# A change to a kernel

A Trainium2 kernel in Tile. Each change is traced through the code before it is run; then its result is given, and at the end why.

## The inputs

From the reference program:

~~~python
D_MODEL = 1024
BATCH = 1
SEQ = 1024
DEPTH = 2
HEAD_DIM = 64
A_HEADS = 6
A_NOPE = 64
A_ROPE = 32
A_V = 64
Q_LORA = 768
KV_LORA = 256
ROPE_THETA = 10000.0
B_HEADS = 6
DILATED_PATTERNS = ((128, 1), (512, 4), (2048, 16))
C_HEADS = 4
IDX_HEADS = 8
IDX_DIM = 64
TOPK_MAX = 256
Q_BLOCK = 128
A_WIDTH = A_HEADS * A_V
B_WIDTH = B_HEADS * HEAD_DIM
C_WIDTH = C_HEADS * HEAD_DIM
MIX_WIDTH = A_WIDTH + B_WIDTH + C_WIDTH
N_ALIBI = B_HEADS + C_HEADS
SPLIT_SIZES = (Q_LORA, KV_LORA, A_ROPE,
               B_WIDTH, B_WIDTH, B_WIDTH,
               C_WIDTH, C_WIDTH, C_WIDTH,
               IDX_HEADS * IDX_DIM, IDX_DIM, IDX_HEADS,
               MIX_WIDTH)
IN_WIDTH = sum(SPLIT_SIZES)
SPLIT_POINTS = [int(v) for v in np.cumsum(SPLIT_SIZES)[:-1]]
ALPHA = (2 * DEPTH) ** 0.25
BETA = (8 * DEPTH) ** -0.25
kernel_name = "hybrid_mla_dilated_dsa_deepnorm"
F32 = jnp.float32
_drawn_inputs = setup_inputs
def setup_inputs(seed: int = 0) -> dict:
    key = jax.random.key(seed)
    ks = jax.random.split(key, 14)
    nrm = jax.random.normal
    return {
        "x": nrm(ks[0], (BATCH, SEQ, D_MODEL), F32),
        "c": nrm(ks[1], (BATCH, D_MODEL), F32),
        "w_ada": nrm(ks[2], (DEPTH, D_MODEL, 3 * D_MODEL), F32) * (0.1 * D_MODEL ** -0.5),
        "b_ada": nrm(ks[3], (DEPTH, 3 * D_MODEL), F32) * 0.02,
        "w_in": nrm(ks[4], (DEPTH, D_MODEL, IN_WIDTH), F32) * D_MODEL ** -0.5,
        "q_norm_g": 1.0 + 0.02 * nrm(ks[5], (DEPTH, Q_LORA), F32),
        "kv_norm_g": 1.0 + 0.02 * nrm(ks[6], (DEPTH, KV_LORA), F32),
        "w_uq": nrm(ks[7], (DEPTH, Q_LORA, A_HEADS * (A_NOPE + A_ROPE)), F32) * Q_LORA ** -0.5,
        "w_uk": nrm(ks[8], (DEPTH, KV_LORA, A_HEADS * A_NOPE), F32) * KV_LORA ** -0.5,
        "w_uv": nrm(ks[9], (DEPTH, KV_LORA, A_HEADS * A_V), F32) * KV_LORA ** -0.5,
        "w_out": nrm(ks[10], (DEPTH, MIX_WIDTH, D_MODEL), F32) * (BETA * MIX_WIDTH ** -0.5),
        "ln_g": 1.0 + 0.02 * nrm(ks[11], (DEPTH, D_MODEL), F32),
        "ln_b": 0.02 * nrm(ks[12], (DEPTH, D_MODEL), F32),
    }
def setup_inputs(seed=0):
    import zlib
    import numpy as np
    out = dict(_drawn_inputs(seed))
    spreads = {}
    factors = {'b_ada': 6.647, 'q_norm_g': 8.0, 'kv_norm_g': 8.0, 'w_uq': 2.985, 'w_uk': 3.328}
    for name, (base, spread) in spreads.items():
        noise = np.random.default_rng([zlib.crc32(name.encode()), seed]).standard_normal(out[name].shape)
        drawn = base * np.exp(spread * noise) if base else spread * noise
        out[name] = __import__('jax').numpy.asarray(drawn.astype(out[name].dtype))
    for name, factor in factors.items():
        out[name] = (out[name] * factor).astype(out[name].dtype)
    return out
~~~

## The kernel

This version passes the check below.

~~~python
import numpy as np
from contextlib import ExitStack
import concourse.bass as bass
import concourse.tile as tile
from concourse import mybir
from concourse._compat import with_exitstack
F32 = mybir.dt.float32
F32R = mybir.dt.float32r
BF16 = mybir.dt.bfloat16
I32 = mybir.dt.int32
AF = mybir.ActivationFunctionType
OP = mybir.AluOpType
AX = mybir.AxisListType
PSUM = bass.MemoryType.PSUM
DRAM = bass.MemoryType.DRAM
DEPTH = 2
D = 1024
S = 1024
P = 128
NB = 8
ALPHA = float((2 * DEPTH) ** 0.25)
NEG = -1.0e30
LOW = -3.0e38
IDX_LEN = [(qb + 1) * P for qb in range(2, NB)]
IDX_OFF = [sum(IDX_LEN[:i]) for i in range(len(IDX_LEN))]
IDX_TOT = sum(IDX_LEN)
NSEL = len(IDX_LEN)
SEL_ACT = (1, 2, 5)
SLOPES = [2.0 ** (-8.0 * (i + 1) / 10.0) for i in range(10)]
DEBUG = None
def pieces(n):
    if n <= 512:
        return [(0, n)]
    w = -(-n // 256) * P
    return [(0, w), (w, n - w)]
class Ring:
    def __init__(self, tiles):
        self.tiles, self.n = list(tiles), 0
    def next(self):
        t = self.tiles[self.n % len(self.tiles)]
        self.n += 1
        return t
@with_exitstack
def trunk(ctx: ExitStack, tc: tile.TileContext, a, out):
    nc = tc.nc
    pe, act, dve, pool, sp = nc.tensor, nc.scalar, nc.vector, nc.gpsimd, nc.sync
    sb = ctx.enter_context(tc.tile_pool(name="sb", bufs=1))
    small = ctx.enter_context(tc.tile_pool(name="small", bufs=3))
    ps_p = ctx.enter_context(tc.tile_pool(name="ps_p", bufs=2, space=PSUM))
    ps_s = ctx.enter_context(tc.tile_pool(name="ps_s", bufs=3, space=PSUM))
    ps_t = ctx.enter_context(tc.tile_pool(name="ps_t", bufs=2, space=PSUM))
    ps_o = ctx.enter_context(tc.tile_pool(name="ps_o", bufs=1, space=PSUM))
    dr = ctx.enter_context(tc.tile_pool(name="dr", bufs=1, space=DRAM))
    def tap(name, ap):
        if DEBUG is not None:
            DEBUG(nc, sp, name, ap)
    def mark(label):
        if DEBUG is not None:
            DEBUG.mark(nc, label)
    H = [sb.tile([P, 1024], F32R, name=f"h{i}") for i in range(16)]
    QK = Ring(sb.tile([P, 1024], F32R, name=f"qk{i}") for i in range(8))
    W = Ring(sb.tile([P, 1024], F32R, name=f"w{i}") for i in range(4))
    V = sb.tile([P, 6 * 1024], F32R, name="v")
    PT = Ring(sb.tile([P, 2, 512], F32R, name=f"pt{i}") for i in range(2))
    WR = Ring(sb.tile([P, 1024], F32, name=f"wr{i}") for i in range(2))
    PR = Ring(sb.tile([P, 512], F32, name=f"pr{i}") for i in range(6))
    BI = Ring(sb.tile([P, 1024], F32, name=f"bi{i}") for i in range(2))
    G = Ring(sb.tile([P, 1024], F32, name=f"g{i}") for i in range(2))
    RW = Ring(sb.tile([P, 512], F32, name=f"rw{i}") for i in range(2))
    acc = sb.tile([P, IDX_TOT], F32, name="acc")
    AC = [acc[:, IDX_TOT - (i + 1) * 1024:IDX_TOT - i * 1024] for i in range(4)]
    scr = sb.tile([P, 1024], mybir.dt.uint8, name="scr")
    scr8 = sb.tile([P, 1024], mybir.dt.uint8, name="scr8")
    o_ps = ps_o.tile([P, 2, 256], F32, name="O")
    ident = sb.tile([P, P], F32, name="ident")
    identb = sb.tile([P, P], BF16, name="identb")
    causb = sb.tile([P, P], BF16, name="causb")
    causf = sb.tile([P, P], F32, name="causf")
    ones = sb.tile([P, 1], F32, name="ones")
    sp.dma_start(ident, a["ident"])
    sp.dma_start(causf, a["causf"])
    dve.tensor_copy(identb, ident)
    dve.tensor_scalar(causb, causf, 0.0, NEG, OP.is_lt, OP.mult)
    dve.memset(ones, 1.0)
    mhalf = sb.tile([P, 1], F32, name="mhalf")
    dve.memset(mhalf, -0.5)
    wi = sb.tile([P, NB, 8], F32, name="wi")
    cs = sb.tile([P, 8], F32, name="cs")
    ccol = sb.tile([P, 8], F32, name="ccol")
    shift = sb.tile([P, 8], F32, name="shift")
    scale1 = sb.tile([P, 8], F32, name="scale1")
    gq = sb.tile([P, 6], F32, name="gq")
    gkv = sb.tile([P, 2], F32, name="gkv")
    scq = sb.tile([P, NB], F32, name="scq")
    cnt = sb.tile([P, NSEL], F32, name="cnt")
    cnt0 = sb.tile([P, NSEL], F32, name="cnt0")
    pas = sb.tile([P, NSEL], F32, name="pas")
    tv = sb.tile([P, NSEL], F32, name="tv")
    Xn = sb.tile([P, NSEL], I32, name="Xn")
    K1 = sb.tile([P, NSEL], I32, name="K1")
    K2 = sb.tile([P, NSEL], I32, name="K2")
    for b in range(NSEL):
        dve.memset(tv[:, b:b + 1], 255.5 if b not in SEL_ACT else 511.5 - IDX_LEN[b])
    Kb = sb.tile([P, NSEL], I32, name="Kb")
    Xb = sb.tile([P, NSEL], I32, name="Xb")
    mb = sb.tile([P, NSEL], I32, name="mb")
    thr = sb.tile([P, NSEL], I32, name="thr")
    y_d = [dr.tile([P, 1024], F32, name=f"y_d{i}") for i in range(8)]
    ga_d = [dr.tile([P, 1024], F32, name=f"ga_d{i}") for i in range(3)]
    cq_d = [dr.tile([P, 1024], F32, name=f"cq_d{i}") for i in range(8)]
    kr_d = dr.tile([32, 1024], F32, name="kr_d")
    g1_d = [dr.tile([1, 1024], F32, name=f"g1_d{i}") for i in range(DEPTH)]
    x1_d = [dr.tile([P, 1024], F32, name=f"x1_d{i}") for i in range(NB)]
    def bc(t):
        return t.bitcast(F32)
    def split_w(src, n, ring=None, lo_eng=None, raw=None):
        raw = raw if raw is not None else WR.next()
        hi, lo = (ring or W).next(), (ring or W).next()
        sp.dma_start(raw[:, :n], src)
        act.activation(hi[:, :n], raw[:, :n], AF.Copy)
        (lo_eng or pool).tensor_tensor(lo[:, :n], raw[:, :n], bc(hi[:, :n]), OP.subtract)
        return hi, lo
    def chain(ps, items):
        for i, (l, r) in enumerate(items):
            pe.matmul(ps, lhsT=l, rhs=r, start=(i == 0), stop=(i == len(items) - 1))
    def three(wh, wl, ah, al):
        return [(wh, ah), (wh, al), (wl, ah)]
    def project(wh, wl, nk, acts, evac):
        for half in range(2):
            cols = slice(half * 512, half * 512 + 512)
            ps = ps_p.tile([P, 512], F32, name="pj")
            items = []
            for k in range(nk):
                ws = slice(k * P, (k + 1) * P)
                items += three(wh[:, ws], wl[:, ws], acts[k][0][:, cols], acts[k][1][:, cols])
            chain(ps, items)
            evac(half, cols, ps)
    HA = [(H[2 * k], H[2 * k + 1]) for k in range(8)]
    def w_chunk(l, i):
        return split_w(a["wt"][l, i], 1024)
    def evac_q(Q, ps, cols, odd):
        r0, r1 = (64, 0) if odd else (0, 64)
        act.activation(Q[r0:r0 + 64, cols], ps[r0:r0 + 64], AF.Copy)
        dve.tensor_tensor(Q[r1:r1 + 64, cols], ps[r0:r0 + 64], bc(Q[r0:r0 + 64, cols]), OP.subtract)
    def evac_k(Kh, Kl, ps, cols):
        act.activation(Kh[64:128, cols], ps[64:128], AF.Copy)
        dve.tensor_tensor(Kl[64:128, cols], ps[64:128], bc(Kh[64:128, cols]), OP.subtract)
    def dup_k(Kh, Kl):
        pool.dma_start(Kh[0:64, :], Kh[64:128, :])
        pool.dma_start(Kl[0:64, :], Kl[64:128, :])
    def silu_gate(dst, ps):
        act.activation(dst, ps, AF.Tanh, scale=0.5)
        dve.scalar_tensor_tensor(dst, dst, 1.0, ps, OP.add, OP.mult)
    sp.dma_start(ccol, a["c"])
    act.activation(cs, ccol, AF.Tanh, scale=0.5)
    dve.scalar_tensor_tensor(cs, cs, 1.0, ccol, OP.add, OP.mult)
    dve.tensor_scalar(cs, cs, 0.5, None, OP.mult)
    def ada(l, t, wr, accum):
        mark("ada")
        dve.memset(accum, 0.0)
        sp.dma_start(accum[0:1, :], a["b_ada"][l, t])
        for k in range(8):
            w = wr.next()
            sp.dma_start(w, a["w_ada"][l, t, k])
            dve.scalar_tensor_tensor(accum, w, cs[:, k:k + 1], accum, OP.mult, OP.add)
    def part_sums(dst, src):
        for n in range(2):
            ps = ps_t.tile([P, 4, P], F32, name="T")
            for j in range(4):
                pe.transpose(ps[:, j, :], src[:, (4 * n + j) * P:(4 * n + j + 1) * P], ident)
            dve.tensor_reduce(dst[:, 4 * n:4 * n + 4], ps, AX.X, OP.add)
    def ada_row(l, accum):
        for n in range(2):
            ps = ps_t.tile([P, 512], F32, name="T")
            pe.matmul(ps[0:1, :], lhsT=ones, rhs=accum[:, n * 512:(n + 1) * 512], start=True, stop=True)
            act.activation(accum[0:1, n * 512:(n + 1) * 512], ps[0:1, :], AF.Identity, bias=1.0)
        sp.dma_start(g1_d[l], accum[0:1, :])
    def softmax(qb, banks, bias, scale):
        n = (qb + 1) * P
        mx = small.tile([P, 2], F32, name="mx")
        den = small.tile([P, 2], F32, name="den")
        out = []
        for i, (o, w) in enumerate(pieces(n)):
            p = PR.next()
            if bias is not None:
                c = (NB - 1 - qb) * P + o
                dve.tensor_tensor_reduce(p[:, :w], banks[i][:, :w], bias[:, c:c + w], 1.0,
                                         mx[:, 0:1] if i else LOW, OP.add, OP.max, accum_out=mx[:, i:i + 1])
            else:
                dve.tensor_scalar(p[:, :w], banks[i][:, :w], 1.0, None, OP.mult, OP.max, accum_out=mx[:, i:i + 1])
            out.append((p, o, w))
        m = mx[:, len(out) - 1:len(out)]
        if bias is not None:
            sc = scale
            dve.tensor_scalar(m, m, -scale, None, OP.mult)
        else:
            sc = scale[:, qb:qb + 1]
            if len(out) > 1:
                dve.tensor_tensor(m, m, mx[:, 0:1], OP.max)
            dve.tensor_scalar(m, m, sc, -1.0, OP.mult, OP.mult)
        for i, (p, o, w) in enumerate(out):
            act.activation(p[:, :w], p[:, :w], AF.Exp, bias=m, scale=sc, accum_out=den[:, i:i + 1])
        d = den[:, 0:1]
        if len(out) > 1:
            dve.tensor_tensor(d, d, den[:, 1:2], OP.add)
        dve.reciprocal(d, d)
        for p, o, w in out:
            pool.tensor_scalar(p[:, :w], p[:, :w], d, 0.5, OP.mult, OP.mult)
        def block(kb):
            p, o, w = out[0] if kb * P < out[0][2] else out[1]
            return p[:, kb * P - o:kb * P - o + P]
        return block
    def attend(lab, passes, vt, mask, bias, scale, y, r0):
        for g in range(NB // 2):
            p = []
            mark(f"S{lab}.{g}")
            for qb in (2 * g, 2 * g + 1):
                n = (qb + 1) * P
                banks = []
                for o, w in pieces(n):
                    ps = ps_s.tile([P, 512], F32, name="S")
                    ms = mask(qb, o, w, n)
                    tot = len(passes) + len(ms)
                    for i, (q, k) in enumerate(passes):
                        pe.matmul(ps[:, :w], lhsT=q[:, qb * P:(qb + 1) * P], rhs=k[:, o:o + w],
                                  start=(i == 0), stop=(i == tot - 1))
                    for i, (m, mo, mw) in enumerate(ms):
                        pe.matmul(ps[:, mo:mo + mw], lhsT=identb, rhs=m, start=False, stop=(i == len(ms) - 1))
                    banks.append(ps)
                p.append(softmax(qb, banks, bias, scale))
            o = o_ps[:, g % 2, :]
            mark(f"PV{lab}.{g}")
            for kp in range(g + 1):
                t = ps_t.tile([P, 512], F32, name="T")
                full = kp < g
                at = [(0, 0, 0), (0, 1, 128), (1, 1, 256)] if not full else \
                     [(0, 0, 0), (0, 1, 128), (1, 0, 256), (1, 1, 384)]
                for kk, j, c in at:
                    pe.transpose(t[:, c:c + P], p[j](2 * kp + kk), ident)
                n = len(at) * P
                pt = PT.next()
                act.activation(pt[:, 0, :n], t[:, :n], AF.Copy)
                dve.tensor_tensor(pt[:, 1, :n], t[:, :n], bc(pt[:, 0, :n]), OP.subtract)
                for kk in range(2):
                    kb = 2 * kp + kk
                    if kk == 1 and not full:
                        oc, pc = slice(128, 256), slice(256, 384)
                    else:
                        oc, pc = slice(0, 256), slice(kk * 256, kk * 256 + 256)
                    for e in range(2):
                        pe.matmul(o[:, oc], lhsT=vt(kb), rhs=pt[:, e, pc], start=(kb == 0 and e == 0),
                                  stop=(kb == 2 * g + 1 and e == 1), skip_group_check=True)
            s = small.tile([P, 256], F32, name="osum", bufs=2)
            lo = s[64 - r0:128 - r0]
            act.activation(lo, o[64:128, :], AF.Copy)
            dve.tensor_tensor(s[r0:r0 + 64], o[0:64, :], lo, OP.add)
            yc = y[r0:r0 + 64, g * 256:(g + 1) * 256]
            pool.tensor_tensor(yc, yc, s[r0:r0 + 64], OP.mult)
    def causal(qb, o, w, n):
        return [(causb, w - P, P)] if o + w == n else []
    KK, QI, BQK, CQK, GA, GB, GC, CKV, CQ = 0, 1, 5, 11, 15, 18, 21, 23, 25
    def natural(tb, wk, n0, n, k0=0):
        ps = ps_p.tile([P, 512], F32, name="pj")
        tok = slice(tb * P, (tb + 1) * P)
        items = []
        for k, (wh, wl) in enumerate(wk):
            ah, al = HA[k0 + k]
            items += [(ah[:, tok], wh), (al[:, tok], wh), (ah[:, tok], wl)]
        chain(ps[:, :n], items)
        return ps
    def evac_v(ps, tb, heads, to):
        Vv = V.rearrange("p (h t c) -> p t h c", h=6, t=NB)
        dst = Vv[:, tb, to:to + heads, :]
        src = ps[:, :heads * 64].rearrange("p (h c) -> p h c", h=heads)
        act.activation(dst[:, :, 0:64], src, AF.Copy)
        dve.tensor_tensor(dst[:, :, 64:128], src, bc(dst[:, :, 0:64]), OP.subtract)
    def vblk(h):
        return lambda kb: V[:, h * 1024 + kb * P:h * 1024 + (kb + 1) * P]
    def mod_h(src, half, k, f):
        cols = slice(half * 512, half * 512 + 512)
        dve.tensor_scalar(f, src, scale1[:, k:k + 1], shift[:, k:k + 1], OP.mult, OP.add)
        act.activation(HA[k][0][:, cols], f, AF.Copy)
        (pool if k % 2 else dve).tensor_tensor(HA[k][1][:, cols], f, bc(HA[k][0][:, cols]), OP.subtract)
    def stage_vb(l, raws=None):
        mark("VBw")
        wv = []
        for k in range(4):
            hi, lo = split_w(a["wvb"][l, k], 784, ring=QK, raw=raws and raws.next())
            for j in range(2):
                wv.append((hi[:, j * 392:(j + 1) * 392], lo[:, j * 392:(j + 1) * 392]))
        return wv
    def indexer(l, wv):
        mark("VB")
        for tb in range(NB):
            ps = natural(tb, wv, 0, 392)
            evac_v(ps, tb, 6, 0)
            dve.tensor_scalar(wi[:, tb, :], ps[:, 384:392], float(8 ** -0.5), 0.125, OP.mult, OP.mult)
        mark("KK")
        wh, wl = w_chunk(l, KK)
        Kh, Kl = QK.next(), QK.next()
        QI_SLOTS = Ring([QK.next() for _ in range(6)])
        ct = BI.next()
        sp.dma_start(ct, a["rope"][1])
        def evac(half, cols, ps):
            evac_k(Kh, Kl, ps, cols)
            kr, krs = RW.next(), PR.next()
            dve.tensor_tensor(kr[0:32, :], ps[0:32], ct[0:32, cols], OP.mult)
            dve.tensor_tensor(krs[0:32, :], ps[32:64], ct[32:64, cols], OP.mult)
            pool.tensor_tensor(kr[0:32, :], kr[0:32, :], krs[0:32, :], OP.add)
            sp.dma_start(kr_d[:, cols], kr[0:32, :])
        project(wh, wl, 8, HA, evac)
        dup_k(Kh, Kl)
        for j in range(4):
            mark(f"qi{j}")
            wh, wl = w_chunk(l, QI + j)
            Q = [QI_SLOTS.next(), QI_SLOTS.next()]
            def evac(half, cols, ps):
                evac_q(Q[0], ps, cols, False)
                evac_q(Q[1], ps, cols, True)
            project(wh, wl, 8, HA, evac)
            for e in range(2):
                h = 2 * j + e
                mark(f"idx{h}")
                for b in range(NSEL):
                    qb, n = b + 2, IDX_LEN[b]
                    for o, w in pieces(n):
                        ps = ps_s.tile([P, 512], F32, name="S")
                        chain(ps[:, :w], [(Q[e][:, qb * P:(qb + 1) * P], K[:, o:o + w]) for K in (Kh, Kl)])
                        t = PR.next()
                        act.activation(t[:, :w], ps[:, :w], AF.Relu)
                        A = acc[:, IDX_OFF[b] + o:IDX_OFF[b] + o + w]
                        if h == 0:
                            dve.tensor_scalar(A, t[:, :w], wi[:, qb, h:h + 1], None, OP.mult)
                        else:
                            dve.scalar_tensor_tensor(A, t[:, :w], wi[:, qb, h:h + 1], A, OP.mult, OP.add)
        for b in range(NSEL):
            d = acc[:, IDX_OFF[b] + IDX_LEN[b] - P:IDX_OFF[b] + IDX_LEN[b]]
            dve.tensor_tensor(d, d, causf, OP.min)
        tap(f"acc{l}", acc)
    def scores(b):
        return acc[:, IDX_OFF[b]:IDX_OFF[b] + IDX_LEN[b]]
    def count(b, op, t, dst):
        s = 0.0 if t is None else t[:, b:b + 1].bitcast(F32)
        dve.tensor_scalar(scr8[:, :IDX_LEN[b]], scores(b), s, None, op, OP.add, accum_out=dst[:, b:b + 1])
    def select(l):
        groups = []
        for b in range(NSEL):
            if groups and (b in SEL_ACT) == groups[-1][2] :
                groups[-1][1] = b + 1
            else:
                groups.append([b, b + 1, b in SEL_ACT])
        mark("bisect")
        dve.memset(Kb, 0)
        for b in range(NSEL):
            count(b, OP.is_ge, None, cnt0)
        dve.tensor_scalar(Xb, cnt0, 255.5, -1.0, OP.is_lt, OP.mult)
        dve.tensor_scalar(Xn, Xb, -(1 << 31), None, OP.bitwise_xor)
        for g0, g1, on_act in groups:
            c = slice(g0, g1)
            for bit in range(30, -1, -1):
                dve.scalar_tensor_tensor(thr[:, c], Kb[:, c], 1 << bit, (Xn if on_act else Xb)[:, c],
                                         OP.bitwise_or, OP.bitwise_xor)
                for b in range(g0, g1):
                    if on_act:
                        act.activation(scr[:, :IDX_LEN[b]], scores(b), AF.Sign, bias=thr[:, b:b + 1].bitcast(F32),
                                       accum_out=cnt[:, b:b + 1])
                    else:
                        count(b, OP.is_ge, thr, cnt)
                if on_act:
                    dve.tensor_tensor(pas[:, c], cnt[:, c], tv[:, c], OP.is_gt)
                    dve.tensor_scalar(mb[:, c], pas[:, c], float(1 << bit), None, OP.mult)
                else:
                    dve.tensor_scalar(mb[:, c], cnt[:, c], 255.5, float(1 << bit), OP.is_gt, OP.mult)
                dve.tensor_tensor(Kb[:, c], Kb[:, c], mb[:, c], OP.bitwise_or)
        dve.tensor_scalar(K1, Kb, 0xFFFF, None, OP.bitwise_and)
        dve.tensor_scalar(K1, K1, 1.0, None, OP.add)
        dve.tensor_scalar(K2, Kb, 16, None, OP.logical_shift_right)
        dve.tensor_scalar(mb, K1, 16, None, OP.logical_shift_right)
        dve.tensor_tensor(K2, K2, mb, OP.add)
        dve.tensor_scalar(K2, K2, 16, None, OP.logical_shift_left)
        dve.tensor_scalar(K1, K1, 0xFFFF, None, OP.bitwise_and)
        dve.tensor_tensor(K1, K1, K2, OP.bitwise_or)
        dve.tensor_tensor(thr, K1, Xb, OP.bitwise_xor)
        dve.memset(cnt, 0.0)
        for b in SEL_ACT:
            count(b, OP.is_ge, thr, cnt)
        dve.tensor_scalar(mb, cnt, 255.5, -1.0, OP.is_gt, OP.mult)
        dve.tensor_tensor(K1, K1, Kb, OP.bitwise_xor)
        dve.tensor_tensor(K1, K1, mb, OP.bitwise_and)
        dve.tensor_tensor(Kb, Kb, K1, OP.bitwise_xor)
        dve.tensor_tensor(thr, Kb, Xb, OP.bitwise_xor)
        dve.memset(cnt, 256.0)
        for b in SEL_ACT:
            count(b, OP.is_gt, None, cnt)
        dve.tensor_scalar(pas, cnt0, 255.5, None, OP.is_gt)
        dve.scalar_tensor_tensor(pas, cnt, 255.5, pas, OP.is_lt, OP.mult)
        dve.tensor_scalar(mb, pas, 1.0, None, OP.subtract)
        dve.tensor_tensor(thr, thr, mb, OP.bitwise_and)
        tap(f"thr{l}", thr.bitcast(F32))
        mark("mask")
        for b in range(NSEL):
            n, A = IDX_LEN[b], scores(b)
            v = thr[:, b:b + 1].bitcast(F32)
            count(b, OP.is_gt, thr, cnt)
            need = small.tile([P, 1], F32, name="need")
            dve.tensor_scalar(need, cnt[:, b:b + 1], -1.0, 256.0, OP.mult, OP.add)
            dve.tensor_scalar(scr[:, :n], A, v, None, OP.is_equal)
            last = 0.0
            for o, w in pieces(n):
                cu = PR.next()
                dve.tensor_tensor_scan(cu[:, :w], scr[:, o:o + w], scr[:, o:o + w], last, OP.add, OP.bypass)
                lastc = small.tile([P, 1], F32, name="lastc")
                if o + w < n:
                    dve.tensor_copy(lastc, cu[:, w - 1:w])
                    last = lastc
                dve.scalar_tensor_tensor(scr[:, o:o + w], cu[:, :w], need, scr[:, o:o + w], OP.is_le, OP.mult)
            dve.scalar_tensor_tensor(scr[:, :n], A, v, scr[:, :n], OP.is_gt, OP.add)
            dve.tensor_scalar(msk(b), scr[:, :n], 1.0, -NEG, OP.subtract, OP.mult)
    def msk(b):
        return acc[:, IDX_OFF[b] // 2:(IDX_OFF[b] + IDX_LEN[b]) // 2].bitcast(BF16)
    def selected(qb, o, w, n):
        if qb < 2:
            return causal(qb, o, w, n)
        return [(msk(qb - 2)[:, o:o + w], 0, w)]
    def heads_bc(l, first, nh, gate0, y0, bias0, mask, extra=None):
        q, gates = {}, {}
        def proj(h):
            mark(f"proj{'C' if extra else 'B'}{h}")
            wh, wl = w_chunk(l, first + h)
            Q, Kh, Kl = QK.next(), QK.next(), QK.next()
            def evac(half, cols, ps):
                evac_q(Q, ps, cols, False)
                evac_k(Kh, Kl, ps, cols)
            project(wh, wl, 8, HA, evac)
            dup_k(Kh, Kl)
            q[h] = [(Q, Kh), (Q, Kl)]
            if h % 2 == 0:
                wh, wl = w_chunk(l, gate0 + h // 2)
                gt = gates[h // 2] = G.next()
                project(wh, wl, 8, HA, lambda half, cols, ps: silu_gate(gt[:, cols], ps))
        proj(0)
        if extra:
            extra()
        proj(1)
        for h in range(nh):
            bias = BI.next()
            sp.dma_start(bias, a["bias"][bias0 + h])
            y = gates[h // 2]
            attend(f'{"C" if extra else "B"}{h}', q[h], vblk(h), mask, bias, 0.125, y, (h % 2) * 64)
            if h % 2 == 1:
                sp.dma_start(y_d[y0 + h // 2], y)
                tap(f"y{l}_{y0 + h // 2}", y)
            if h + 2 < nh:
                proj(h + 2)
    def values_c(l):
        mark("VC")
        wv = []
        for k in range(2):
            hi, lo = split_w(a["wvc"][l, k], 1024)
            for j in range(4):
                wv.append((hi[:, j * 256:(j + 1) * 256], lo[:, j * 256:(j + 1) * 256]))
        for tb in range(NB):
            evac_v(natural(tb, wv, 0, 256), tb, 4, 0)
    def latents(l):
        for i in range(8):
            mark(f"lat{i}")
            wh, wl = w_chunk(l, CKV + i)
            def evac(half, cols, ps):
                raw = RW.next()
                act.activation(raw, ps, AF.Copy)
                sp.dma_start(cq_d[i][:, cols], raw)
            project(wh, wl, 8, HA, evac)
        for i in range(3):
            mark(f"ga{i}")
            wh, wl = w_chunk(l, GA + i)
            def evac(half, cols, ps):
                raw = RW.next()
                silu_gate(raw, ps)
                sp.dma_start(ga_d[i][:, cols], raw)
            project(wh, wl, 8, HA, evac)
    def norm_r(dst, src, n, eps, mul):
        dve.tensor_scalar(dst, src, 1.0 / n, eps, OP.mult, OP.add)
        pool.tensor_tensor(dst, dst, mhalf.to_broadcast(list(dst.shape)), OP.pow)
        if mul != 1.0:
            dve.tensor_scalar(dst, dst, mul, None, OP.mult)
    def mla(l):
        sp.dma_start(gq, a["gq"][l])
        sp.dma_start(gkv, a["gkv"][l])
        CK = HA[0:2]
        CA = HA[2:8]
        rk = small.tile([P, NB], F32, name="rk", bufs=1)
        def squares(sums, raw, i):
            if i == 0:
                act.activation(sums, raw, AF.Square)
            else:
                act.activation(raw, raw, AF.Square)
                pool.tensor_tensor(sums, sums, raw, OP.add)
        mark("ckv")
        sums = AC[0]
        for i in range(2):
            raw = WR.next()
            sp.dma_start(raw, cq_d[i])
            squares(sums, raw, i)
        part_sums(rk, sums)
        norm_r(rk, rk, 256, 1e-6, 1.0)
        r = []
        for n in range(2):
            r.append(ps_s.tile([P, 512], F32, name="S"))
            for j in range(4):
                tb = 4 * n + j
                pe.transpose(r[n][:, j * P:(j + 1) * P], rk[:, tb:tb + 1].to_broadcast([P, P]), ident)
        for i in range(2):
            raw = WR.next()
            sp.dma_start(raw, cq_d[i])
            for n in range(2):
                c = slice(n * 512, n * 512 + 512)
                dve.scalar_tensor_tensor(raw[:, c], raw[:, c], gkv[:, i:i + 1], r[n], OP.mult, OP.mult)
            act.activation(CK[i][0], raw, AF.Copy)
            dve.tensor_tensor(CK[i][1], raw, bc(CK[i][0]), OP.subtract)
            tap(f"ckv{l}_{i}", raw)
        mark("VA")
        wh, wl = split_w(a["wuv"][l], 768)
        def values(h0, nh, to):
            for tb in range(NB):
                ps = ps_p.tile([P, 512], F32, name="pj")
                tok = slice(tb * P, (tb + 1) * P)
                items = []
                for k in range(2):
                    ws = slice(k * 384 + h0 * 64, k * 384 + (h0 + nh) * 64)
                    items += [(CK[k][0][:, tok], wh[:, ws]), (CK[k][1][:, tok], wh[:, ws]), (CK[k][0][:, tok], wl[:, ws])]
                chain(ps[:, :nh * 64], items)
                evac_v(ps, tb, nh, to)
        values(0, 2, 4)
        values(2, 4, 0)
        mark("cq")
        sums = AC[1]
        for i in range(6):
            raw = WR.next()
            sp.dma_start(raw, cq_d[2 + i])
            act.activation(CA[i][0], raw, AF.Copy, scale=gq[:, i:i + 1])
            dve.scalar_tensor_tensor(CA[i][1], raw, gq[:, i:i + 1], bc(CA[i][0]), OP.mult, OP.subtract)
            squares(sums, raw, i)
        part_sums(scq, sums)
        norm_r(scq, scq, 768, 1e-6, float(96 ** -0.5))
        tap(f"scq{l}", scq)
        mark("krA")
        KA = [[QK.next(), QK.next()], [QK.next(), QK.next()]]
        QA = Ring([QK.next() for _ in range(4)])
        kr = WR.next()
        for i in range(4):
            sp.dma_start(kr[i * 32:(i + 1) * 32, :], kr_d)
        for e in range(2):
            rr = slice(64, 128) if e == 0 else slice(0, 64)
            act.activation(KA[e][0][rr, :], kr[rr, :], AF.Copy)
            dve.tensor_tensor(KA[e][1][rr, :], kr[rr, :], bc(KA[e][0][rr, :]), OP.subtract)
        ct = []
        for e in range(2):
            ct.append(BI.next())
            sp.dma_start(ct[e], a["rope"][e])
        kraw = AC[0]
        def keys(p):
            mark(f"uk{p}")
            wh, wl = split_w(a["wuk"][l, p], 256)
            def evac(half, cols, ps):
                act.activation(kraw[:, cols], ps, AF.Copy)
            project(wh, wl, 2, CK, evac)
        def key(h):
            e = h % 2
            rr = slice(0, 64) if e == 0 else slice(64, 128)
            act.activation(KA[e][0][rr, :], kraw[rr, :], AF.Copy)
            dve.tensor_tensor(KA[e][1][rr, :], kraw[rr, :], bc(KA[e][0][rr, :]), OP.subtract)
        def query(h):
            mark(f"uq{h}")
            wh, wl = split_w(a["wuq"][l, h], 768)
            Q = QA.next(), QA.next()
            def evac(half, cols, ps):
                raw = PR.next()
                dve.tensor_tensor(raw, ps, ct[h % 2][:, cols], OP.mult)
                act.activation(Q[0][:, cols], raw, AF.Copy)
                pool.tensor_tensor(Q[1][:, cols], raw, bc(Q[0][:, cols]), OP.subtract)
            project(wh, wl, 6, CA, evac)
            return Q
        q, y = {}, {}
        keys(0)
        key(0)
        q[0] = query(0)
        for h in range(6):
            if h % 2 == 0:
                key(h + 1)
            elif h < 5:
                keys((h + 1) // 2)
                key(h + 1)
            if h < 5:
                q[h + 1] = query(h + 1)
            if h % 2 == 0:
                y[h // 2] = G.next()
                sp.dma_start(y[h // 2], ga_d[h // 2])
            Kh, Kl = KA[h % 2]
            Qh, Ql = q[h]
            attend(f'A{h}', [(Qh, Kh), (Ql, Kh), (Qh, Kl)], vblk((h + 4) % 6), causal, None, scq, y[h // 2], (h % 2) * 64)
            if h % 2 == 1:
                sp.dma_start(y_d[h // 2], y[h // 2])
                tap(f"y{l}_{h // 2}", y[h // 2])
    def out_proj(l):
        last = l == DEPTH - 1
        mark("wo")
        order = [3, 4, 5, 6, 7, 0, 1, 2]
        wo = {}
        slots = Ring(W.tiles + [V[:, i * 1024:(i + 1) * 1024] for i in range(6)] + QK.tiles)
        for k in order:
            wo[k] = split_w(a["w_out"][l, k], 1024, ring=slots, lo_eng=dve)
        Y = {}
        for k in order:
            raw = WR.next()
            sp.dma_start(raw, y_d[k])
            hi, lo = HA[k]
            act.activation(hi, raw, AF.Copy)
            dve.tensor_tensor(lo, raw, bc(hi), OP.subtract)
            Y[k] = (hi, lo)
        g1, lg, lb = [RW.next(), RW.next()], BI.next(), BI.next()
        for n in range(2):
            sp.dma_start(g1[n], g1_d[l][:, n * 512:(n + 1) * 512].to_broadcast([P, 512]))
        sp.dma_start(lg, a["ln_g"][l].to_broadcast([P, 1024]))
        sp.dma_start(lb, a["ln_b"][l].to_broadcast([P, 1024]))
        X = Ring(AC)
        xs = []
        for tb in range(NB):
            tok = slice(tb * P, (tb + 1) * P)
            xr = G.next()
            mark(f"out{tb}")
            sp.dma_start(xr, a["x"][tb] if l == 0 else x1_d[tb])
            r = X.next()
            st = small.tile([P, 2, 6], F32, name="st")
            for n in range(2):
                cols = slice(n * 512, (n + 1) * 512)
                ps = (ps_p if n else ps_s).tile([P, 512], F32, name="pj" if n else "S")
                items = []
                for k in order:
                    yh, yl = Y[k]
                    w0, w1 = wo[k]
                    items += [(yh[:, tok], w0[:, cols]), (yl[:, tok], w0[:, cols]), (yh[:, tok], w1[:, cols])]
                chain(ps, items)
                dve.tensor_tensor(r[:, cols], ps, g1[n], OP.mult)
                dve.scalar_tensor_tensor(r[:, cols], xr[:, cols], ALPHA, r[:, cols], OP.mult, OP.add)
                dve.bn_stats(st[:, n, :], r[:, cols])
            mv = small.tile([P, 2], F32, name="mv")
            dve.bn_aggr(mv, st)
            rs = small.tile([P, 1], F32, name="rs")
            dve.tensor_scalar(rs, mv[:, 1:2], 1e-5, None, OP.add)
            pool.tensor_tensor(rs, rs, mhalf, OP.pow)
            dve.tensor_scalar(r, r, mv[:, 0:1], rs, OP.subtract, OP.mult)
            pool.tensor_tensor(r, r, lg, OP.mult)
            pool.tensor_tensor(r, r, lb, OP.add)
            if last:
                sp.dma_start(out[tb], r)
                continue
            sp.dma_start(x1_d[tb], r)
            tap(f"x1_{tb}", r)
            xs.append(r)
            if tb % 4 == 3:
                mark("hT")
                for k in range(8):
                    t = ps_t.tile([P, 512], F32, name="T")
                    for j in range(4):
                        pe.transpose(t[:, j * P:(j + 1) * P], xs[j][:, k * P:(k + 1) * P], ident)
                    mod_h(t, tb // 4, k, PR.next())
                xs = []
    xh = Ring(PR.tiles + RW.tiles)
    raw0 = []
    for k in range(8):
        raw0.append(xh.next())
        sp.dma_start(raw0[k], a["xt"][k, :, 0:512])
    start = Ring([*WR.tiles, *G.tiles, *BI.tiles])
    ada(0, 1, start, AC[0])
    ada(0, 0, start, AC[1])
    part_sums(scale1, AC[0])
    dve.tensor_scalar(scale1, scale1, 1.0, None, OP.add)
    part_sums(shift, AC[1])
    wv = stage_vb(0, Ring(AC[2:]))
    mark("h0")
    for k in range(8):
        mod_h(raw0[k], 0, k, raw0[k])
    for k in range(8):
        raw = xh.next()
        sp.dma_start(raw, a["xt"][k, :, 512:1024])
        mod_h(raw, 1, k, raw)
    for l in range(DEPTH):
        tap(f"h{l}", bc(HA[3][0]))
        indexer(l, wv)
        heads_bc(l, BQK, 6, GB, 3, 0, lambda *_: [])
        latents(l)
        select(l)
        heads_bc(l, CQK, 4, GC, 6, 6, selected, extra=lambda: values_c(l))
        mla(l)
        if l + 1 < DEPTH:
            more = Ring(AC[2:])
            for n in range(DEPTH):
                ada(n, 2, more, AC[1])
                ada_row(n, AC[1])
            ada(1, 1, more, AC[1])
            part_sums(scale1, AC[1])
            dve.tensor_scalar(scale1, scale1, 1.0, None, OP.add)
            ada(1, 0, more, AC[1])
            part_sums(shift, AC[1])
        out_proj(l)
        if l + 1 < DEPTH:
            wv = stage_vb(l + 1)
def consts():
    f = np.float32
    ident = np.eye(P, dtype=f)
    i, j = np.arange(P)[:, None], np.arange(P)[None, :]
    causf = np.where(j <= i, f(3.0e38), f(LOW)).astype(f)
    pos = np.arange(S, dtype=f)
    freqs = (f(10000.0) ** (-np.arange(0, 32, 2, dtype=f) / f(32))).astype(f)
    ang = (freqs[:, None] * pos[None, :]).astype(f)
    cos, sin = np.cos(ang).astype(f), np.sin(ang).astype(f)
    rot = np.concatenate([cos, cos, -sin, sin], 0)
    one = np.ones((64, S), f)
    rope = np.stack([np.concatenate([one, rot], 0), np.concatenate([rot, one], 0)])
    d = np.arange(P)[:, None] + (NB - 1) * P - np.arange(NB * P)[None, :]
    c = (d <= 128).astype(np.float64) + ((d <= 512) & (d % 4 == 0)) + (d % 16 == 0)
    logc = np.where((d >= 0) & (c > 0), np.log(np.maximum(c, 1.0)), -np.inf)
    bias = []
    for h in range(10):
        s = f(SLOPES[h])
        b = -(np.float64(s) * d)
        if h < 6:
            b = b + logc
        b = 8.0 * b
        bias.append(np.where(np.isfinite(b), b, NEG).astype(f))
    return {"ident": ident, "causf": causf, "rope": rope, "bias": np.stack(bias)}
def layout(x, c, w_ada, b_ada, w_in, q_norm_g, kv_norm_g, w_uq, w_uk, w_uv, w_out, ln_g, ln_b):
    L = DEPTH
    C = np.ascontiguousarray
    o = {"cq": 0, "ckv": 768, "kr": 1024, "qb": 1056, "kb": 1440, "vb": 1824, "qc": 2208, "kc": 2464, "vc": 2720,
         "qi": 2976, "ki": 3488, "wi": 3552, "g": 3560}
    r = np.arange
    ch = [np.concatenate([o["kr"] + r(32), o["kr"] + 16 + r(16), o["kr"] + r(16), o["ki"] + r(64)])]
    ch += [o["qi"] + i * P + r(P) for i in range(4)]
    ch += [np.concatenate([o["qb"] + h * 64 + r(64), o["kb"] + h * 64 + r(64)]) for h in range(6)]
    ch += [np.concatenate([o["qc"] + h * 64 + r(64), o["kc"] + h * 64 + r(64)]) for h in range(4)]
    ch += [o["g"] + i * P + r(P) for i in range(8)]
    ch += [o["ckv"] + i * P + r(P) for i in range(2)]
    ch += [o["cq"] + i * P + r(P) for i in range(6)]
    w = w_in.reshape(L, 8, P, -1)
    wt = np.stack([w[:, :, :, i].transpose(0, 2, 1, 3).reshape(L, P, 1024) for i in ch], 1)
    vb = w[:, :, :, np.concatenate([o["vb"] + r(384), o["wi"] + r(8)])]
    wvb = vb.reshape(L, 4, 2, P, 392).transpose(0, 1, 3, 2, 4).reshape(L, 4, P, 784)
    vc = w[:, :, :, o["vc"] + r(256)]
    wvc = vc.reshape(L, 2, 4, P, 256).transpose(0, 1, 3, 2, 4).reshape(L, 2, P, 1024)
    uq = w_uq.reshape(L, 6, P, 6, 96)
    n, ro = r(64), 64 + r(32)
    sw = np.concatenate([ro[16:], ro[:16]])
    even, odd = np.concatenate([n, ro, sw]), np.concatenate([ro, sw, n])
    wuq = np.stack([uq[:, :, :, h, :][..., odd if h % 2 else even].transpose(0, 2, 1, 3).reshape(L, P, 768)
                    for h in range(6)], 1)
    wuk = w_uk.reshape(L, 2, P, 3, P).transpose(0, 3, 2, 1, 4).reshape(L, 3, P, 256)
    wuv = w_uv.reshape(L, 2, P, 384).transpose(0, 2, 1, 3).reshape(L, P, 768)
    return {
        "x": C(x.reshape(NB, P, D)), "xt": C(x.reshape(S, D).T.reshape(8, P, S)),
        "c": C(c.reshape(8, P).T), "w_ada": C(w_ada.reshape(L, 8, P, 3, 1024).transpose(0, 3, 1, 2, 4)),
        "b_ada": C(b_ada.reshape(L, 3, 1, 1024)), "wt": C(wt), "wvb": C(wvb), "wvc": C(wvc), "wuq": C(wuq),
        "wuk": C(wuk), "wuv": C(wuv), "w_out": C(w_out.reshape(L, 8, P, 1024)),
        "gq": C(q_norm_g.reshape(L, 6, P).transpose(0, 2, 1)), "gkv": C(kv_norm_g.reshape(L, 2, P).transpose(0, 2, 1)),
        "ln_g": C(ln_g.reshape(L, 1, 1024)), "ln_b": C(ln_b.reshape(L, 1, 1024)),
    }
def kernel(**inputs):
    import concourse.bacc as bacc
    from concourse.bass_utils import run_bass_kernel_spmd
    host = layout(**{k: np.asarray(v) for k, v in inputs.items()}) | consts()
    nc = bacc.Bacc("TRN2", target_bir_lowering=False, num_devices=1)
    arrays, args = {}, {}
    for name, v in host.items():
        arrays[f"in_{name}_dram"] = v
        args[name] = nc.dram_tensor(f"in_{name}_dram", v.shape, mybir.dt.from_np(v.dtype), kind="ExternalInput").ap()
    out = nc.dram_tensor("out_0_dram", (NB, P, D), F32, kind="ExternalOutput").ap()
    with tile.TileContext(nc) as tc:
        trunk(tc, args, out)
    r = run_bass_kernel_spmd(nc, [arrays], core_ids=[0])
    return r.results[0]["out_0_dram"].reshape(1, S, D)
~~~

## The check

Each version is built for the chip and then run in the instruction-level simulator with its race detector on. The run must end, and the outputs must be finite and agree with the reference within bounds. A version can fail by a data race, a semaphore race, a deadlock, NaN or inf, wrong values, a read of memory that it has not written, or a refusal by the build. The simulator fills memory that was never written with NaN and refuses most reads of bytes that still belong to an earlier tile. Tile gives a tile its slot at its first write; tiles of one tag take their slots in the order in which the code first writes them, while other ready work may be reordered; a deadlock over slots is found when the kernel is built. The race detector takes semaphore waits and drains, with what follows from them, as order. Queue order serves between TensorE's matmuls and transposes, except in the row-tile case below; on another engine it does not order a compute instruction's write after an earlier compute instruction's read, whatever the distance. It also counts as data races, when nothing orders them, two engines on one PSUM bank and 32-partition quadrant, reads included; two matmuls from different row tiles of one tiling mode into one bank and quadrant; and two Pool instructions in which different Q7 cores both read or both write the same 16 partitions, the cores being counted from each operand's start partition. A wait on an engine's compute instruction covers its earlier compute instructions. Most reads of SBUF or PSUM bytes last written under another tensor's name are refused, padding included.

## Change 1, to the kernel above

~~~diff
--- before.py
+++ after.py
@@ -25,7 +25,7 @@
 IDX_OFF = [sum(IDX_LEN[:i]) for i in range(len(IDX_LEN))]
 IDX_TOT = sum(IDX_LEN)
 NSEL = len(IDX_LEN)
-SEL_ACT = (1, 2, 5)
+SEL_ACT = (3, 4, 5)
 SLOPES = [2.0 ** (-8.0 * (i + 1) / 10.0) for i in range(10)]
 DEBUG = None
 def pieces(n):
@@ -165,13 +165,13 @@
             dve.scalar_tensor_tensor(accum, w, cs[:, k:k + 1], accum, OP.mult, OP.add)
     def part_sums(dst, src):
         for n in range(2):
-            ps = ps_t.tile([P, 4, P], F32, name="T")
+            ps = ps_p.tile([P, 4, P], F32, name="pj")
             for j in range(4):
                 pe.transpose(ps[:, j, :], src[:, (4 * n + j) * P:(4 * n + j + 1) * P], ident)
             dve.tensor_reduce(dst[:, 4 * n:4 * n + 4], ps, AX.X, OP.add)
     def ada_row(l, accum):
         for n in range(2):
-            ps = ps_t.tile([P, 512], F32, name="T")
+            ps = ps_p.tile([P, 512], F32, name="pj")
             pe.matmul(ps[0:1, :], lhsT=ones, rhs=accum[:, n * 512:(n + 1) * 512], start=True, stop=True)
             act.activation(accum[0:1, n * 512:(n + 1) * 512], ps[0:1, :], AF.Identity, bias=1.0)
         sp.dma_start(g1_d[l], accum[0:1, :])
@@ -210,8 +210,8 @@
             p, o, w = out[0] if kb * P < out[0][2] else out[1]
             return p[:, kb * P - o:kb * P - o + P]
         return block
-    def attend(lab, passes, vt, mask, bias, scale, y, r0):
-        for g in range(NB // 2):
+    def attend(lab, passes, vt, mask, bias, scale, y, r0, order=(0, 1, 2, 3), done=None):
+        for g in order:
             p = []
             mark(f"S{lab}.{g}")
             for qb in (2 * g, 2 * g + 1):
@@ -256,6 +256,8 @@
             dve.tensor_tensor(s[r0:r0 + 64], o[0:64, :], lo, OP.add)
             yc = y[r0:r0 + 64, g * 256:(g + 1) * 256]
             pool.tensor_tensor(yc, yc, s[r0:r0 + 64], OP.mult)
+            if done:
+                done(g)
     def causal(qb, o, w, n):
         return [(causb, w - P, P)] if o + w == n else []
     KK, QI, BQK, CQK, GA, GB, GC, CKV, CQ = 0, 1, 5, 11, 15, 18, 21, 23, 25
@@ -343,19 +345,13 @@
         s = 0.0 if t is None else t[:, b:b + 1].bitcast(F32)
         dve.tensor_scalar(scr8[:, :IDX_LEN[b]], scores(b), s, None, op, OP.add, accum_out=dst[:, b:b + 1])
     def select(l):
-        groups = []
-        for b in range(NSEL):
-            if groups and (b in SEL_ACT) == groups[-1][2] :
-                groups[-1][1] = b + 1
-            else:
-                groups.append([b, b + 1, b in SEL_ACT])
         mark("bisect")
         dve.memset(Kb, 0)
         for b in range(NSEL):
             count(b, OP.is_ge, None, cnt0)
         dve.tensor_scalar(Xb, cnt0, 255.5, -1.0, OP.is_lt, OP.mult)
         dve.tensor_scalar(Xn, Xb, -(1 << 31), None, OP.bitwise_xor)
-        for g0, g1, on_act in groups:
+        for g0, g1, on_act in ((0, SEL_ACT[0], False), (SEL_ACT[0], NSEL, True)):
             c = slice(g0, g1)
             for bit in range(30, -1, -1):
                 dve.scalar_tensor_tensor(thr[:, c], Kb[:, c], 1 << bit, (Xn if on_act else Xb)[:, c],
@@ -422,8 +418,8 @@
         if qb < 2:
             return causal(qb, o, w, n)
         return [(msk(qb - 2)[:, o:o + w], 0, w)]
-    def heads_bc(l, first, nh, gate0, y0, bias0, mask, extra=None):
-        q, gates = {}, {}
+    def heads_bc(l, first, nh, gate0, y0, bias0, mask, extra=None, after=None):
+        q, gates, r = {}, {}, None
         def proj(h):
             mark(f"proj{'C' if extra else 'B'}{h}")
             wh, wl = w_chunk(l, first + h)
@@ -452,6 +448,9 @@
                 tap(f"y{l}_{y0 + h // 2}", y)
             if h + 2 < nh:
                 proj(h + 2)
+            if h == 1 and after:
+                r = after()
+        return r
     def values_c(l):
         mark("VC")
         wv = []
@@ -483,11 +482,10 @@
         pool.tensor_tensor(dst, dst, mhalf.to_broadcast(list(dst.shape)), OP.pow)
         if mul != 1.0:
             dve.tensor_scalar(dst, dst, mul, None, OP.mult)
-    def mla(l):
+    CK, CA = HA[0:2], HA[2:8]
+    def latents_back(l):
         sp.dma_start(gq, a["gq"][l])
         sp.dma_start(gkv, a["gkv"][l])
-        CK = HA[0:2]
-        CA = HA[2:8]
         rk = small.tile([P, NB], F32, name="rk", bufs=1)
         def squares(sums, raw, i):
             if i == 0:
@@ -505,7 +503,7 @@
         norm_r(rk, rk, 256, 1e-6, 1.0)
         r = []
         for n in range(2):
-            r.append(ps_s.tile([P, 512], F32, name="S"))
+            r.append(ps_p.tile([P, 512], F32, name="pj"))
             for j in range(4):
                 tb = 4 * n + j
                 pe.transpose(r[n][:, j * P:(j + 1) * P], rk[:, tb:tb + 1].to_broadcast([P, P]), ident)
@@ -518,6 +516,17 @@
             act.activation(CK[i][0], raw, AF.Copy)
             dve.tensor_tensor(CK[i][1], raw, bc(CK[i][0]), OP.subtract)
             tap(f"ckv{l}_{i}", raw)
+        mark("cq")
+        sums = AC[1]
+        for i in range(6):
+            raw = WR.next()
+            sp.dma_start(raw, cq_d[2 + i])
+            act.activation(CA[i][0], raw, AF.Copy, scale=gq[:, i:i + 1])
+            dve.scalar_tensor_tensor(CA[i][1], raw, gq[:, i:i + 1], bc(CA[i][0]), OP.mult, OP.subtract)
+            squares(sums, raw, i)
+        part_sums(scq, sums)
+        norm_r(scq, scq, 768, 1e-6, float(96 ** -0.5))
+        tap(f"scq{l}", scq)
         mark("VA")
         wh, wl = split_w(a["wuv"][l], 768)
         def values(h0, nh, to):
@@ -531,18 +540,8 @@
                 chain(ps[:, :nh * 64], items)
                 evac_v(ps, tb, nh, to)
         values(0, 2, 4)
-        values(2, 4, 0)
-        mark("cq")
-        sums = AC[1]
-        for i in range(6):
-            raw = WR.next()
-            sp.dma_start(raw, cq_d[2 + i])
-            act.activation(CA[i][0], raw, AF.Copy, scale=gq[:, i:i + 1])
-            dve.scalar_tensor_tensor(CA[i][1], raw, gq[:, i:i + 1], bc(CA[i][0]), OP.mult, OP.subtract)
-            squares(sums, raw, i)
-        part_sums(scq, sums)
-        norm_r(scq, scq, 768, 1e-6, float(96 ** -0.5))
-        tap(f"scq{l}", scq)
+        return values
+    def mla(l, values, background):
         mark("krA")
         KA = [[QK.next(), QK.next()], [QK.next(), QK.next()]]
         QA = Ring([QK.next() for _ in range(4)])
@@ -584,23 +583,29 @@
         keys(0)
         key(0)
         q[0] = query(0)
+        key(1)
+        q[1] = query(1)
+        values(2, 4, 0)
         for h in range(6):
-            if h % 2 == 0:
-                key(h + 1)
-            elif h < 5:
-                keys((h + 1) // 2)
-                key(h + 1)
-            if h < 5:
-                q[h + 1] = query(h + 1)
             if h % 2 == 0:
                 y[h // 2] = G.next()
                 sp.dma_start(y[h // 2], ga_d[h // 2])
             Kh, Kl = KA[h % 2]
             Qh, Ql = q[h]
-            attend(f'A{h}', [(Qh, Kh), (Ql, Kh), (Qh, Kl)], vblk((h + 4) % 6), causal, None, scq, y[h // 2], (h % 2) * 64)
+            def done(g, yt=y[h // 2], yo=HA[h // 2]):
+                c = slice(g * 256, g * 256 + 256)
+                act.activation(yo[0][:, c], yt[:, c], AF.Copy)
+                pool.tensor_tensor(yo[1][:, c], yt[:, c], bc(yo[0][:, c]), OP.subtract)
+            attend(f'A{h}', [(Qh, Kh), (Ql, Kh), (Qh, Kl)], vblk((h + 4) % 6), causal, None, scq, y[h // 2],
+                   (h % 2) * 64, (3, 2, 1, 0), done if h % 2 else None)
             if h % 2 == 1:
-                sp.dma_start(y_d[h // 2], y[h // 2])
                 tap(f"y{l}_{h // 2}", y[h // 2])
+            if h < 4:
+                if h % 2 == 0:
+                    keys(h // 2 + 1)
+                key(h + 2)
+                q[h + 2] = query(h + 2)
+            background(h)
     def out_proj(l):
         last = l == DEPTH - 1
         mark("wo")
@@ -690,18 +695,22 @@
         heads_bc(l, BQK, 6, GB, 3, 0, lambda *_: [])
         latents(l)
         select(l)
-        heads_bc(l, CQK, 4, GC, 6, 6, selected, extra=lambda: values_c(l))
-        mla(l)
-        if l + 1 < DEPTH:
-            more = Ring(AC[2:])
-            for n in range(DEPTH):
-                ada(n, 2, more, AC[1])
-                ada_row(n, AC[1])
-            ada(1, 1, more, AC[1])
-            part_sums(scale1, AC[1])
-            dve.tensor_scalar(scale1, scale1, 1.0, None, OP.add)
-            ada(1, 0, more, AC[1])
-            part_sums(shift, AC[1])
+        values = heads_bc(l, CQK, 4, GC, 6, 6, selected, extra=lambda: values_c(l), after=lambda: latents_back(l))
+        more = Ring(AC[2:])
+        def background(h):
+            if l or h > 3:
+                return
+            if h < 2:
+                ada(h, 2, more, AC[1])
+                ada_row(h, AC[1])
+            elif h == 2:
+                ada(1, 1, more, AC[1])
+                part_sums(scale1, AC[1])
+                dve.tensor_scalar(scale1, scale1, 1.0, None, OP.add)
+            else:
+                ada(1, 0, more, AC[1])
+                part_sums(shift, AC[1])
+        mla(l, values, background)
         out_proj(l)
         if l + 1 < DEPTH:
             wv = stage_vb(l + 1)
~~~

### Trace

1. Hunks in order.
 - `SEL_ACT` becomes (3, 4, 5); it feeds the `tv` memset, the groups and the fix-up counts.
 - `part_sums` and `ada_row` move from tag "T" in `ps_t` to tag "pj" in `ps_p`.
 - `attend` gains `order` and `done(g)`.
 - `select` uses two fixed groups, (0, 3, False) and (3, 6, True).
 - `heads_bc` gains `after`, called at h == 1, and returns its result.
 - `mla` is split. `latents_back` holds ckv, cq and `values(0, 2, 4)`; its `r` tiles move to "pj".
 - `mla` proper gets `values(2, 4, 0)`, a reordered key/query schedule, a `done` writing `HA[h // 2]`, and a `background` call. The store to `y_d[h // 2]` disappears.
 - The main loop passes `latents_back` and `background`.

2. `SEL_ACT`. IDX_LEN is 384, 512, 640, 768, 896, 1024. `tv` is 255.5 for b = 0..2 and 511.5 − n for b = 3, 4, 5, that is −256.5, −384.5, −512.5. The groups 0:3 on VectorE and 3:6 on ScalarE match that split, and the later loops `for b in SEL_ACT` cover the same columns. A sign sum above 511.5 − n corresponds to the same count threshold of 256. This closes.

3. Tag "pj". `[P, 4, P]` F32 is 2048 bytes per partition, one bank, the same as `[P, 512]`. The pools keep 2 + 3 + 2 + 1 = 8 banks. In `latents_back`, the two `r` tiles occupy both "pj" slots. Is another "pj" tile needed before they are released? The next is in cq's `part_sums`, after the `scalar_tensor_tensor` reads of `r[n]` for both i. Nothing those reads depend on needs a "pj" tile that comes later, so there is no cycle.

4. `order=(3, 2, 1, 0)`. `o_ps[:, g % 2, :]` gives halves 1, 0, 1, 0, still alternating. Each group's first matmul uses start=True on kb == 0, e == 0, over a 256-column half. The Trainium skill says that this clears the bits of the whole 2 KiB bank in those quadrants. The previous group is finished by then, since its matmuls precede in issue order, and clearing bits leaves its data. For kp = 0 with g > 0 the first write is 256 columns wide, so every column of the half is set before accumulation. For g = 0, kk = 0 also covers slice(0, 256). This closes.

5. `after` at h == 1. Do the C heads still need the buffers that `latents_back` overwrites? `proj(2)` is called at h = 0 and `proj(3)` at h = 1 before `after()`, so the last reads of `HA` as hidden state precede the writes to `CK` and `CA`. `values(0, 2, 4)` writes V heads 4 and 5, while C heads read `vblk(0..3)`. The masks fill acc columns 0..2112 (4224 / 2); `AC[1]` starts at 4224 − 2048 = 2176 and `AC[0]` at 3200. Both clear the masks by at least 64 columns. `AC[2:]`, which overlaps the masks, is used only in `background`, inside `mla`. This closes.

6. `mla` rings. KA takes 4 and QA takes 4 of the 8 QK tiles. `key(h + 2)` and `query(h + 2)` follow `attend` of h, whose KA pair and QA pair they reuse. `kraw` from `keys(0)` serves `key(0)` and `key(1)`; `keys(1)` comes at h = 0, after `key(1)`, and serves `key(2)` and then `key(3)` at h = 1. This closes for `kraw` itself.

7. `done` writes `yo = HA[h // 2]`, and `CK = HA[0:2]`. Does anything still read CK then? Trips: h = 0 runs `attend` without done, then `keys(1)`. At h = 1, `done(3..0)` writes all 1024 columns of `HA[0][0]` and `HA[0][1]`. At h = 2, `h % 2 == 0` holds and `keys(2)` runs `project(wh, wl, 2, CK, evac)`, reading `HA[0]` as the first latent chunk. It now holds the gated output of heads 0 and 1. `key(4)` and `key(5)` therefore come from wrong latents. This is ordered by the dependencies, so it is not a race but wrong data in heads 4 and 5, in both layers. At h = 3, `HA[1]` is overwritten after `keys(2)`, harmless; at h = 5, `HA[2]` is `CA[0]`, last read by `query(5)` at h = 3, harmless.

8. The removed store. Old: `sp.dma_start(y_d[h // 2], y[h // 2])` in `mla` wrote `y_d[0..2]`. Who writes them now? `heads_bc` writes `y_d[y0 + h // 2]` with y0 = 3 for B (3, 4, 5) and y0 = 6 for C (6, 7). No other line writes `y_d`.

9. Who reads them? `out_proj` has `order = [3, 4, 5, 6, 7, 0, 1, 2]` and `for k in order: raw = WR.next(); sp.dma_start(raw, y_d[k])`. Did the diff alter that loop? The hunk at −584 ends at old line 606 and new line 611; the next starts at old 690, new 695. Both differ by 5, so every line between is unchanged. For k = 0, 1, 2 the loop reads DRAM tiles with no write anywhere in the program, already in layer 0. It then writes `HA[0..2]` from `raw`, discarding what `done` left there.

10. What such a read yields: `y_d[0]` is a separate tile with its own name, `y_d0`. No write of it exists, so the read is of memory without a writer. If it ran, its bytes would be the NaN fill.

11. `background`. h = 0 and 1 write `g1_d[0]` and `g1_d[1]`; h = 2 and 3 write `scale1` and `shift`, all before `out_proj`, which reads them. `ada` uses `AC[1]`, whose cq sums were consumed in `latents_back`. In layer 1 it returns at once. This closes.

12. Ranking. The read of `y_d[0..2]` with no writer is certain on every schedule and is met in layer 0's `out_proj`. The stale CK of step 7 is also certain, but it would only show as a difference at the final comparison. The forecast is a refused read of never-written memory; NaN would be the second form of the same fault.

Verdict before the run: it reads memory that it has not written, or goes out of bounds (chance of passing: 2 in 100).

### Result

The version produced NaN or inf.

~~~text
NonfiniteError: y_d1_162 has 131072 nan elements, 100%
~~~

## Trying a fix

Steps 8 to 10 found this fault: `y_d1_162` is the tile `y_d1`, all 131072 = 128 × 1024 elements NaN. Step 7's overwrite of `HA[0]` needs mending too. So does `values(2, 4, 0)`: `W` has four tiles, and `query(0)` overwrites the pair holding `wuv` before it.

~~~diff
--- before.py
+++ after.py
@@ -581,4 +581,5 @@
             return Q
         q, y = {}, {}
+        values(2, 4, 0)
         keys(0)
         key(0)
@@ -586,5 +587,4 @@
         key(1)
         q[1] = query(1)
-        values(2, 4, 0)
         for h in range(6):
             if h % 2 == 0:
@@ -598,5 +598,5 @@
                 pool.tensor_tensor(yo[1][:, c], yt[:, c], bc(yo[0][:, c]), OP.subtract)
             attend(f'A{h}', [(Qh, Kh), (Ql, Kh), (Qh, Kl)], vblk((h + 4) % 6), causal, None, scq, y[h // 2],
-                   (h % 2) * 64, (3, 2, 1, 0), done if h % 2 else None)
+                   (h % 2) * 64, (3, 2, 1, 0), done if h in (3, 5) else None)
             if h % 2 == 1:
                 tap(f"y{l}_{h // 2}", y[h // 2])
@@ -604,4 +604,7 @@
                 if h % 2 == 0:
                     keys(h // 2 + 1)
+                    if h == 2:
+                        for g in range(4):
+                            done(g, y[0], HA[0])
                 key(h + 2)
                 q[h + 2] = query(h + 2)
@@ -617,4 +620,7 @@
         Y = {}
         for k in order:
+            if k < 3:
+                Y[k] = HA[k]
+                continue
             raw = WR.next()
             sp.dma_start(raw, y_d[k])
~~~

`out_proj` takes chunks 0 to 2 from `HA`, where `done` split them. `HA[0]` is filled after `keys(2)` read it; `y[0]` survives in its `G` tile until h = 4. `HA[1]` and `HA[2]` are filled after their last readers. `values(2, 4, 0)` now reads `wuv` intact. The main risk is a Pool race between the 64-partition multiply and the full-height subtract, though the ScalarE copy stands between them. That leaves a good chance. Chance of passing: 85 in 100.

The patched version passed the check.

The pass confirms that with the five hunks together the output is finite and within bounds; the patched version was not run on a chip. It removes the loads of `y_d[0..2]`, which have no writer, and adds no order beyond what the data need. It gives up the early write of `HA[0]`, now after `keys(2)`, and the place of `values(2, 4, 0)` behind the first two queries. No run tested the hunks for `HA[0]` and `wuv` alone, so neither is proven.

## Why change 1 failed

The check's statement decides the case: the simulator fills memory that was never written with NaN. Before the change, the store after each odd head in `mla` came ahead of `out_proj`'s load of the same tile.

Two more rules apply. A buffer may take new data only after the last reader of the old: in the old code `HA[0]` got the gated output in `out_proj`, after all of `mla`. A tile from a ring of four holds its data for three further `next()` calls: in the old code `values(2, 4, 0)` ran before any other weights were split.

A chip would be harmed (not run): by the code, `out_proj` would overwrite `HA[0..2]`, which hold what `done` wrote, with whatever the unwritten DRAM held.

The trace in hindsight. The place of the fault was forecast right, but the kind, as the check names it, was not: step 12 forecast a "refused read of never-written memory", and the message reports NaN, naming the tile that is read; NaN was named there only as the second form. Steps 8 and 9 decided it.

Step 5's "`AC[2:]`, which overlaps the masks, is used only in `background`" is false: `stage_vb(0, Ring(AC[2:]))` uses it too, before any mask exists, and so does `X = Ring(AC)` in `out_proj`, after the last read of the layer's masks.

Step 6 counted the `QK` tiles but not those of `W`, and missed that `wuv` is overwritten: `wuv` takes two of the four, `keys(0)` the other two, and `query(0)` the first two again. The patched version runs `values(2, 4, 0)` before `keys(0)`. Step 7's overwritten `CK` is gone from it too, since `HA[0]` is written after `keys(2)`. No run shows either fault alone.

To carry over. When a change replaces a store to a DRAM tile with a result kept in SBUF, check every remaining load of that tile, including loads in functions the diff leaves alone. When a use is moved later, also count the ring's `next()` calls between the load and the use.
